# A change to a kernel

A Trainium2 kernel in raw Bass. Each change is traced through the code before it is run; then its result is given, and at the end why.

## The inputs

From the reference program:

~~~python
D_MODEL = 1024
BATCH = 1
SEQ = 128
DEPTH = 2
DEC_BATCH = 1
DEC_SEQ = 512
PAST_LEN = 128
GRID_W = 64
HEAD_DIM = 64
N_Q_HEADS = 8
N_KV_HEADS = 2
Q_PER_KV = N_Q_HEADS // N_KV_HEADS
ATTN_W = N_Q_HEADS * HEAD_DIM
KV_W = N_KV_HEADS * HEAD_DIM
WINDOW = 128
BLOCK = 128
ATTN_SCALE = 0.125
ROPE_THETA = 10000.0
NEG = -1e30
RWKV_HEADS = 4
RWKV_W = RWKV_HEADS * HEAD_DIM
DECAY_RANK = 64
ICLR_RANK = 64
GATE_RANK = 128
SHIFT_WIDTH = 3
DECAY_SCALE = 0.6065306597126334
GN_EPS = 64e-5
RWKV_IN_W = 3 * RWKV_W + GATE_RANK + 2 * DECAY_RANK + 2 * ICLR_RANK
RWKV_SPLITS = (RWKV_W, 2 * RWKV_W, 3 * RWKV_W, 3 * RWKV_W + GATE_RANK,
               3 * RWKV_W + GATE_RANK + 2 * DECAY_RANK)
FNET_GROUPS = 4
FNET_W = FNET_GROUPS * HEAD_DIM
MIX_W = ATTN_W + RWKV_W + FNET_W
IN_W = ATTN_W + 2 * KV_W + RWKV_IN_W + FNET_W
IN_SPLITS = (ATTN_W, ATTN_W + KV_W, ATTN_W + 2 * KV_W, ATTN_W + 2 * KV_W + RWKV_IN_W)
D_FF = -(-8 * D_MODEL // (3 * 256)) * 256
RMS_EPS = 1e-6
~~~

The reference program's inputs, by name, type and shape:

~~~text
x_prompt: float32 [1, 128, 1024]
x_sample: float32 [1, 512, 1024]
cache_k: float32 [1, 2, 128, 2, 64]
cache_v: float32 [1, 2, 128, 2, 64]
state_rwkv: float32 [1, 2, 2, 4, 64, 64]
c: float32 [1, 1024]
c_ctx: float32 [1024]
w_ada: float32 [2, 1024, 6144]
b_ada: float32 [2, 6144]
norm_mix_g: float32 [2, 1024]
norm_ffn_g: float32 [2, 1024]
w_in: float32 [2, 1024, 2176]
w_out: float32 [2, 1024, 1024]
attn_sink: float32 [2, 8]
rwkv_shift_w: float32 [2, 3, 1152]
rwkv_w0: float32 [2, 2, 256]
rwkv_w_up: float32 [2, 2, 64, 256]
rwkv_a0: float32 [2, 2, 256]
rwkv_a_up: float32 [2, 2, 64, 256]
rwkv_g_up: float32 [2, 128, 256]
rwkv_k_k: float32 [2, 256]
rwkv_k_a: float32 [2, 256]
rwkv_r_k: float32 [2, 4, 64]
rwkv_ln_g: float32 [2, 256]
rwkv_ln_b: float32 [2, 256]
ffn_w_in: float32 [2, 1024, 5632]
ffn_w_out: float32 [2, 2816, 1024]
norm_final_g: float32 [1024]
~~~

## The kernel

This version passes the check below. Parts that the changes do not touch are left out, as marked.

~~~python
import math
import numpy as np
import concourse.bass as bass
from concourse import mybir
from contextlib import ExitStack
D = 1024
NC_ = 128
NL = 512
T = NL + NC_
DEPTH = 2
KT = D // 128
DFF = 2816
# ... lines 13 to 27 left out
PARTS = ((0, 6), (6, 12), (12, 17), (17, 22))
# ... lines 29 to 32 left out
QW = T // 4
# ... lines 34 to 36 left out
def chunk_order():
    proj = [("rw", i) for i in range(5)] + [("q", 0), ("q", 1), ("k", 0), ("v", 0), ("fn", 0), ("fn", 1)]
    order = [(0, "ada", i) for i in range(4)]
    for l in range(DEPTH):
        ahead = [(l + 1, "ada", i) for i in range(8)] if l + 1 < DEPTH else []
# ... lines 42 to 52 left out
        order += wo[:2] + ahead[:2] + wo[2:3] + ahead[2:4] + wo[3:] + ahead[4:6]
# ... lines 54 to 56 left out
        order += ffn[:1] + ahead[6:] + ffn[1:]
# ... lines 58 to 82 left out
UNITS = split_units()
NUNIT = len(UNITS)
UNIT_OF = {x[0]: n for n, x in enumerate(UNITS)}
NPROJ = UNIT_OF[("out", 0)]
FFN0 = UNIT_OF[("gate", 0)]
# ... lines 88 to 180 left out
    def __init__(self, sem, per_layer, primed=0):
        self.sem, self.per, self.made, self.primed = sem, per_layer, 0, primed
# ... lines 183 to 185 left out
    def upto(self, l, n):
        assert l * self.per + n + self.primed > 0
        return l * self.per + n + self.primed
# ... lines 189 to 194 left out
        self.eng, self.sem, self.n = eng, sem, 0
# ... lines 196 to 201 left out
def build(nc, I, O):
# ... lines 203 to 209 left out
    with ctx:
# ... lines 211 to 235 left out
        mats = sb("mats", [128, 9, 128])
# ... lines 237 to 272 left out
        with ExitStack() as part:
            def sbp(name, shape):
                return part.enter_context(nc.sbuf_tensor(name, shape, f32r))
# ... lines 276 to 283 left out
        h_lo = sbr("h_lo", [128, KT, T])
# ... lines 285 to 296 left out
        ident, swapm, onesD, ones64, mean64 = (mats[:, i, :] for i in range(5))
# ... lines 298 to 312 left out
        rot = mixv(15366, T)
# ... lines 314 to 366 left out
        rate_sq = (e01[:, 0, :], rot)
# ... lines 368 to 376 left out
        ps = [PS[:, i, :] for i in range(8)]
# ... lines 378 to 395 left out
        wh_ready = sig("wh_ready", NUNIT)
        wl_ready = sig("wl_ready", NUNIT, primed=4)
# ... lines 398 to 406 left out
        sq_used = sig("sq_used", 2 * (KT - 1))
        sq_pair = sig("sq_pair", 6)
# ... lines 409 to 494 left out
        def unit_weights(l, u):
# ... lines 496 to 500 left out
            elif u == NPROJ:
                parts = [rows_[:, 0:2, :].rearrange("p a t -> p (a t)")[:, 0:nk * 128].rearrange("p (k c) -> p k c", k=nk)
                         for rows_ in (row_lo[:, 13:15, :], in_lo[:, 4:6, :])]
            else:
                if u < NPROJ:
                    flat = (win0, win1)[u % 2].rearrange("p i c -> p (i c)")
                elif u == FFN0 + 2:
                    flat = wsplit
                elif u < FFN0 + 2 * NPLAIN:
                    flat = UNIT_AT[u % 2]
                else:
                    flat = F2_AT[(u - FFN0 - 2 * NPLAIN) % KT % 3]
# ... lines 513 to 532 left out
        def fast_in(q):
            first, second, left, right = slice(0, 4), slice(4, 8), slice(0, TH), slice(TH, T)
# ... lines 535 to 538 left out
        KK_SUM = [ps[4][:, 128 + QW * t:128 + QW * t + QW] for t in range(2)]
# ... lines 540 to 563 left out
        def _(e):
            e.dma_start(crow[0:8, :], I["c"][0].rearrange("(a p) -> a p", p=128)).then_inc(ld_const, 16)
            e.dma_start(crow[8:16, :], I["c_ctx"].rearrange("(a p) -> a p", p=128)).then_inc(ld_const, 16)
            e.dma_start(mats[:, :, :], I["t_mats"]).then_inc(ld_const, 16)
# ... lines 568 to 592 left out
            for n, (l, kind, i) in enumerate(CHUNKS):
# ... lines 594 to 602 left out
                if n >= SLOTS:
# ... lines 604 to 606 left out
                    elif old[0] == "f1" and old[1] >= NPLAIN:
# ... lines 608 to 618 left out
                elif kind == "rw":
                    w_ = 256 if i < 4 else 128
                    e.dma_start(dst[:, :, 0:w_], src(I["w_in"], 768 + 256 * i, w_)).then_inc(done, 16)
                elif kind == "q":
# ... lines 623 to 626 left out
                elif kind in ("k", "v", "fn"):
                    c0 = {"k": 512, "v": 640, "fn": 1920 + 128 * i}[kind]
                    e.dma_start(dst[:, :, 0:128], src(I["w_in"], c0, 128)).then_inc(done, 16)
                elif kind == "wo":
# ... lines 631 to 634 left out
                                    wo[l, 256 * g:256 * g + 256, c0:c0 + 256].rearrange(
                                        "(k p) c -> p k c", p=64)).then_inc(done, 16)
                    e.dma_start(dst[:, 4:8, :], wo[l, 512:1024, c0:c0 + 256].rearrange(
                        "(k p) c -> p k c", p=128)).then_inc(done, 16)
                elif kind == "f1":
                    for g in range(2):
                        e.dma_start(dst[:, :, 128 * g:128 * g + 128],
                                    src(I["ffn_w_in"], DFF * g + 128 * i, 128)).then_inc(done, 16)
                else:
                    a, b = PARTS[i // 4]
                    c0 = 256 * (i % 4)
                    e.dma_start(ring[:, sl, 0:(b - a) * 256].rearrange("p (k c) -> p k c", k=b - a),
                                I["ffn_w_out"][l, 128 * a:128 * b, c0:c0 + 256].rearrange(
                                    "(k p) c -> p k c", p=128)).then_inc(done, 16)
            e.wait_ge(sp_done.sem, sp_done.upto(DEPTH - 1, 7 * NFAST))
            e.dma_start(grow, I["norm_final_g"].partition_broadcast(128)).then_inc(ld_grow, 16)
            for t in range(5):
                e.wait_ge(y_act if t % 2 else y_dve, t // 2 + 1)
                dst = O["y_s"][0, 128 * t:128 * t + 128, :] if t < 4 else O["y_p"][0]
                e.dma_start(dst, xo[:, t, :]).then_inc(y_stored, 16)
            e.wait_ge(y_stored, 80)
        @block.gpsimd
        def _(e):
            own = Own(e, pool_own)
            nc.gpsimd.memset(eps[:, 0:1], RMS_EPS).then_inc(mn_zero, 1)
            nc.gpsimd.memset(eps[:, 1:2], 1e-12).then_inc(mn_zero, 1)
            nc.gpsimd.memset(eps[:, 2:3], GN_EPS).then_inc(mn_zero, 1)
            nc.gpsimd.memset(ones[:, :], 1.0).then_inc(mn_zero, 1)
            nc.gpsimd.memset(csil[:, :, :], 0.0).then_inc(mn_zero, 1)
            params(e, 0)
            e.wait_ge(mn_zero, 5)
            e.wait_ge(xT_ps, 11)
            for l in range(DEPTH):
                def weight_low(u):
# ... lines 669 to 676 stand in the diff
                    e.dma_start(attmask[:, :], I["t_attmask"]).then_inc(ld_tab, 16)
                    e.dma_start(reset[:, :], I["t_reset"]).then_inc(ld_tab, 16)
                layer_before(e, l)
                nc.gpsimd.memset(raw[:, :, 0:1], 0.0)
                nc.gpsimd.memset(raw[:, :, 513:514], 0.0)
                nc.gpsimd.memset(raw[:, :, 642:643], 0.0).then_inc(pads_zero(), 1)
                def rate_raw(t):
                    e.wait_ge(conv_out.sem, conv_out.upto(l, 4))
                    nc.gpsimd.tensor_scalar(rate[t], ush[:, 2 + t, :], par[:, PR_KK + t:PR_KK + t + 1], None,
                                            MUL).then_inc(kk_raw(), 1)
                def bonus_raw(t):
                    nc.gpsimd.tensor_tensor(bon[t], ush[:, t, :], ush[:, 2 + t, :], MUL).then_inc(rk_raw(), 1)
                def bonus_weighted(t):
                    e.wait_ge(rk_raw.sem, rk_raw.upto(l, t + 1))
                    nc.gpsimd.tensor_scalar(bon[t], bon[t], par[:, PR_RK + t:PR_RK + t + 1], None,
# ... lines 692 to 698 stand in the diff
                        kind(t)
                e.wait_ge(ld_rope.sem, ld_rope.upto(l, 16))
                for r in range(5):
                    weight_low(UNIT_OF[("q", 2)] + r)
                    dst = qt[:, r, 0:NL] if r < 4 else kt[:, 0:NL]
                    e.wait_ge(rot_raw.sem, rot_raw.upto(l, r + 1))
                    nc.gpsimd.tensor_tensor(dst, raw[:, r % 2, 0:NL], rope[:, 0, :], MUL).then_inc(rot_cos(), 1)
                weight_low(NPROJ - 1)
                for t in range(2):
                    bonus_weighted(t)
                taken(e, l, ("kvT", 0))
                e.dma_start(O["new_k"][0, l].rearrange("s h d -> s (h d)"), kvout[:, :]).then_inc(kv_stored(16), 16)
                e.dma_start(O["new_v"][0, l].rearrange("s h d -> s (h d)"), vtok[:, 512:640]).then_inc(kv_stored(16), 16)
                def state_in(t):
                    e.wait_ge(s0_ps.sem, s0_ps.upto(l, 2 * t))
                    for d in range(2):
                        for g in range(2):
                            e.dma_start(s0in[0:64, d, 64 * g:64 * g + 64],
                                        I["state_rwkv"][0, l, d, 2 * t + g]).then_inc(ld_state[t](16), 16)
                def unit_diagonals(g):
                    for n, (p, ht, d, t) in enumerate(GROUPS[g]):
                        e.wait_ge(lp_sb.sem, lp_sb.upto(l, 4 * g + n + 1))
                        nc.gpsimd.tensor_tensor(E1D[p], LP[p][:, :, BA, :],
                                                eye64[:, :].unsqueeze(1).to_broadcast([128, 2, 64]), ADD).then_inc(
                                                    diag_sb(), 1)
                    for n, (p, ht, d, t) in enumerate(GROUPS[g]):
                        e.wait_ge(left_sb.sem, left_sb.upto(l, 24 * g + n + 1))
                        nc.gpsimd.tensor_tensor(D2[p][:, 1, :, :], D2[p][:, 0, :, :],
                                                eye64[:, :].unsqueeze(1).to_broadcast([128, 2, 64]), ADD).then_inc(
                                                    unit_sb(), 1)
                state_in(0)
                unit_diagonals(0)
                state_in(1)
                for g in range(1, 4):
# ... lines 733 to 740 left out
                def add_squares(la, which, k):
                    e.wait_ge(sq_ready.sem, sq_ready.upto(la, which * KT + k + 1))
                    nc.gpsimd.tensor_tensor(sq[:, 1, :], sq[:, 1, :], sq[:, 0, :], ADD).then_inc(sq_pair(), 1)
                for u in range(NPROJ, FFN0):
                    weight_low(u)
                    k = u - NPROJ - 2
# ... lines 747 to 750 left out
                for u in range(FFN0, NUNIT):
                    weight_low(u)
# ... lines 753 to 756 left out
        def _(e):
# ... lines 758 to 772 left out
            def quarters(out, w, k, n, v):
                for c in range(4):
                    last = mm(out[32 * c:32 * c + 32, 0:QW], w, v[:, QW * c:QW * c + QW], start=(k == 0), stop=(k == n - 1))
                return last
            def spread(lat, cx, v):
                for at, n, c in ((0, QW, 0), (QW, QW, 1), (2 * QW, QW, 2), (3 * QW, NL - 3 * QW, 3), (NL, NC_, 3)):
                    w = mats[:, 5 + c, :]
                    out = cx[:, at - NL:at - NL + n] if at >= NL else lat[:, at:at + n]
                    last = mm(out, w, v[:, at - QW * c:at - QW * c + n], start=True, stop=True)
                return last
            for l in range(DEPTH):
# ... lines 784 to 787 left out
                def chunk(name, of=None):
                    key = (l if of is None else of,) + name
# ... lines 790 to 794 left out
                def norm_part(la, which, k):
# ... lines 796 to 799 left out
                    done = sq_used if k < KT - 1 else nsum_ready
                    quarters(ps[5], onesD[:, 0:32], k, KT, sq[:, k % 2, :]).then_inc(
                        done(), 1)
                def pair_part(which, k):
                    if k < KT - 2 and k not in PAIR_ENDS:
                        return
                    la = l if which else l + 1
                    if k in PAIR_ENDS:
                        e.wait_ge(sq_pair.sem, sq_pair.upto(l, (0 if which else 3) + k // 2 + 1))
                        quarters(ps[5], onesD[:, 0:32], k - 1, KT, sq[:, 1, :]).then_inc(sq_used(2), 2)
                    else:
                        norm_part(la, which, k)
                def last_part(k):
                    if k in PAIR_ENDS:
                        e.wait_ge(sq_pair.sem, sq_pair.upto(l, 3 + k // 2 + 1))
                    else:
                        e.wait_ge(sq_ready.sem, sq_ready.upto(DEPTH, k + 1))
                    if k in PAIR_ENDS or k >= KT - 2:
                        for at, c0, step in ((0, 0, 128), (128, NL, 0)):
                            for c in range(4):
                                last = mm(ps[5][32 * c:32 * c + 32, at:at + 128], onesD[:, 0:32],
                                          sq[:, k % 2, c0 + step * c:c0 + step * c + 128],
                                          start=(k == 1 and at == 0), stop=(k == KT - 1), skip_group_check=True)
                        last.then_inc((sq_used if k < KT - 1 else nsum_ready).sem, 2 if k in PAIR_ENDS else 1)
                    if k >= 1:
                        e.wait_ge(xo_sb, k)
                    for t in range(5):
                        out = ps[4 + 2 * (k % 2)][:, 128 * t:128 * t + 128] if t < 4 else ps[7][:, 0:128]
                        last = tr(out, x[:, k, 128 * t:128 * t + 128], ident)
                    last.then_inc(xo_ps, 1)
                def warm(n, bank=6):
                    for _ in range(n):
                        mm(ps[bank][:, 0:256], ident, mats[:, 0:2, :], start=True, stop=True)
                def inverse(which):
                    lat, cx = begin(("inv", which))
                    e.wait_ge(rms_inv.sem, rms_inv.upto(l, which + 1))
# ... lines 836 to 843 stand in the diff
                    if j >= 2:
                        e.wait_ge(mrow_sb.sem, mrow_sb.upto(la, j - 1))
                    bank = ps[6 + j % 2]
                    w = [chunk(("ada", 2 * j + i), la)[:, 0:2048].rearrange("p (k c) -> p k c", k=KT) for i in range(2)]
                    for k in range(KT):
                        for c in range(4):
                            last = mm(bank[32 * c:32 * c + 32, 0:128], csil[:, k, :],
                                      w[c // 2][:, k, 128 * (c % 2):128 * (c % 2) + 128],
                                      start=(k == 0), stop=(k == KT - 1))
                    last.then_inc(ada_done(2), 2)
                def ada_cols(j, la):
                    e.wait_ge(mrow_sb.sem, mrow_sb.upto(la, j + 1))
                    bank, at = (ps[4], 8 * ADA_BLOCK[j]) if j < 4 else (ps[5], 8 * j) if j < 11 else (ps[7], 256)
                    last = mm(bank[:, at:at + 8], mrow[:, :],
                              ident.rearrange("p (g s) -> p g s", g=4)[:, :, 0:2], start=True, stop=True)
                    last.then_inc(mcol_ps(), 1)
                def unit(u, order, total, first=0):
                    name, ck, g, nk = UNITS[u]
                    if first == 0:
                        begin(name)
                        e.wait_ge(wl_ready.sem, wl_ready.upto(l, u + 1))
                    i, lat, cx = acc_item(name)
                    which = 0 if u < NPROJ else 1
                    hi, lo = ((in_hi, in_lo) if which == 0 else (h_hi, h_lo)) if name[0] != "f2" else (hid_hi, hid_lo)
                    if name[0] == "out":
                        hi, lo = row_hi, row_lo
                    w_hi, w_lo = unit_weights(l, u)[2:]
                    for n, (k, p) in enumerate(order, first):
                        if u in (0, FFN0) and p == 0:
                            e.wait_ge(h_ready.sem, h_ready.upto(l, which * KT + k + 1))
                        if u in (0, FFN0) and p == 2:
                            e.wait_ge(hl_ready.sem, hl_ready.upto(l, which * KT + k + 1))
                        if name[:2] == ("f2", 0) and p == 0:
                            e.wait_ge(hid_split.sem, hid_split.upto(l, PARTS[name[2]][0] + k + 1))
                        if u == NPROJ and p == 0:
                            e.wait_ge(row_high.sem, row_high.upto(l, ROW_AT[k] + 1))
                        if u == NPROJ and p == 2:
                            e.wait_ge(row_low.sem, row_low.upto(l, ROW_AT[k] + 1))
                        w = (w_lo if p == 1 else w_hi)[:, k, :]
                        v = (lo[:, ROW_LO[k], :] if lo is row_lo else lo[:, k, :]) if p == 2 else (
                            hi[k] if hi is row_hi else hi[:, k, :])
# ... lines 885 to 925 left out
                if l == 0:
# ... lines 927 to 931 left out
                    ada_rows(0, l)
# ... lines 933 to 935 left out
                    ada_rows(1, l)
                    inverse(0)
                    ada_cols(1, l)
                    warm(8)
# ... lines 940 to 946 left out
                if l > 0:
                    warm(4)
                if l > 0:
                    inverse(0)
                warm(4, 3 if l > 0 else 6)
                if l > 0:
                    first_two(0)
                else:
                    for k0 in (0, KT // 2):
# ... lines 956 to 959 left out
                        if k0 == 0:
                            ada_rows(2, l)
                            ada_rows(3, l)
# ... lines 963 to 968 left out
                ada_rows(4, l)
                for m in range(2, 9):
                    whole(UNIT_OF[("rw", m)])
                    if m % 2 == 0:
                        ada_cols(3 + m // 2, l)
                    if m % 2 == 1:
                        ada_rows(4 + m // 2, l)
# ... lines 976 to 981 left out
                whole(UNIT_OF[("q", 0)])
                whole(UNIT_OF[("q", 1)])
# ... lines 984 to 986 left out
                whole(UNIT_OF[("q", 2)])
                swap(1)
                whole(UNIT_OF[("q", 3)])
                swap(2)
                whole(UNIT_OF[("k", 0)])
                swap(3)
                whole(UNIT_OF[("v", 0)])
                swap(4)
                whole(UNIT_OF[("fn", 0)])
# ... lines 996 to 1000 left out
                ada_rows(8, l)
                fn1 = [(k, 2) for k in range(KT)] + [(k, p) for k in range(KT) for p in range(2)]
                unit(UNIT_OF[("fn", 1)], fn1[:KT], 3 * KT).then_inc(lo_read(), 1)
                ada_cols(8, l)
                unit(UNIT_OF[("fn", 1)], fn1[KT:14], 3 * KT, KT)
                e.wait_ge(kk_inv.sem, kk_inv.upto(l, 2))
                for t in range(2):
                    spread(*KINV[t], rate_sq[t][:, 0:QW]).then_inc(kinv_ps(), 1)
                unit(UNIT_OF[("fn", 1)], fn1[14:20], 3 * KT, 14)
# ... lines 1010 to 1013 left out
                unit(UNIT_OF[("fn", 1)], fn1[20:], 3 * KT, 20)
# ... lines 1015 to 1023 left out
                ada_rows(9, l)
# ... lines 1025 to 1053 left out
                ada_rows(10, l)
# ... lines 1055 to 1067 left out
                rows_of = (slice(0, 64), slice(64, 128))
# ... lines 1069 to 1072 left out
                def products(g, n):
# ... lines 1074 to 1076 left out
                    tiles = [(hd, rows_of[hd], rows_of[ck], rows_of[1 - ck],
                              slice(128 * t + 64 * ck, 128 * t + 64 * ck + 64)) for ck in range(2) for hd in range(2)]
# ... lines 1079 to 1085 left out
                def token_tiles(g, n):
# ... lines 1087 to 1092 left out
                    c = slice(128 * t, 128 * t + 128)
# ... lines 1094 to 1098 left out
                def score_products(m):
                    b, j = ATT[m]
                    at = 0
                    for kind, t, nt in key_runs(b):
                        w = 128 * nt
                        for g in range(2):
                            r = slice(64 * g, 64 * g + 64)
# ... lines 1106 to 1110 left out
                def attention(first, last_pair, items_before, scored, then):
# ... lines 1112 to 1147 left out
                    for m in range(first, last_pair + 2):
                        if m < last_pair and m >= first + scored:
                            scores(m)
                        if m == first == NATT_A:
                            ada_rows(11, l)
# ... lines 1153 to 1177 left out
                def recurrence(first, last_group, items_before, pairs_before):
# ... lines 1179 to 1193 left out
                    for g in range(first, last_group):
# ... lines 1195 to 1223 left out
                        def sides(there, i):
                            hd, ck, cs, os = halves[i]
                            return hd, (os if there else cs), cs, slice(64 * hd, 64 * hd + 64)
# ... lines 1227 to 1329 left out
                        def quads(n):
                            p, ht, d, t = group[n]
                            e.wait_ge(ug_sb.sem, ug_sb.upto(l, base + n + 1))
                            tiles = [(rows_of[hd], hd, ps[2 * p + ck], rows_of[ck], slice(64 * hd, 64 * hd + 64))
# ... lines 1334 to 1351 left out
                        for i, (p, ht, d, t, hf, ck) in enumerate(chain_steps(group)):
# ... lines 1353 to 1357 left out
                            if need is None and g == CTX_GROUP:
                                e.wait_ge(ctx_zero.sem, ctx_zero.upto(l, 1))
                            elif need is None:
# ... lines 1361 to 1383 left out
                            if g == len(GROUPS) - 1 and i in (6, 7):
                                e.wait_ge(y_sb.sem, y_sb.upto(l, base + 2))
                                unit(NPROJ, early[2 * (i - 6):2 * (i - 5)], 3 * KT, 2 * (i - 6))
# ... lines 1387 to 1391 left out
                ahead = l + 1 if l + 1 < DEPTH else None
# ... lines 1393 to 1397 left out
                for t in range(2):
                    lat, cx = post_begin(("mean", t))
                    both(lat, cx, mean64, 0, 1, ush[:, 2 + t, :]).then_inc(post_ready(), 1)
                unit(NPROJ, early[in_chain:n0], 3 * KT, in_chain)
                for t in range(2):
                    lat, cx = post_begin(("var", t))
                    e.wait_ge(ysq_ready.sem, ysq_ready.upto(l, t + 1))
                    quarters(lat, mean64[:, 48:80], 0, 1, e01[:, t, :]).then_inc(post_ready(), 1)
                unit(NPROJ, early[n0:], 3 * KT, n0)
                unit(NPROJ + 1, early[:n1], 3 * KT)
                for t in range(2):
                    lat, cx = post_begin(("vinv", t))
                    e.wait_ge(var_inv.sem, var_inv.upto(l, t + 1))
                    spread(lat, cx, e01[:, t, 0:QW]).then_inc(post_ready(), 1)
                for a, b, t in ((n1, n2, 0), (n2, n3, 1), (n3, len(early), None)):
                    unit(NPROJ + 1, early[a:b], 3 * KT, a)
                    if t is not None:
                        lat, cx = post_begin(("g", t))
                        both(lat, cx, lora[:, 2, 128 * t:128 * t + 128], 0, 1, ush[:, 6, :]).then_inc(post_ready(), 1)
                post_taken(e, l, ("g", 0))
                post_taken(e, l, ("g", 1))
                if ahead:
                    ada_rows(0, ahead)
                unit(NPROJ, late, 3 * KT, len(early))
                unit(NPROJ + 1, late, 3 * KT, len(early))
                for m in range(2, KT):
                    unit(NPROJ + m, early + late, 3 * KT)
                    pair_part(1, m - 2)
                    if ahead and m == 3:
                        ada_cols(0, ahead)
                        ada_rows(1, ahead)
                    if ahead and m == 5:
                        ada_cols(1, ahead)
                        ada_rows(2, ahead)
# ... lines 1432 to 1442 stand in the diff
                if ahead:
                    ada_cols(3, ahead)
                for u in range(FFN0 + 2, FFN0 + 2 * NPLAIN):
                    whole(u)
                for part in range(len(PARTS)):
                    for si in fast_pairs(part):
                        for q in range(7):
                            product(si, q)
                    for m in range(KT):
                        whole(UNIT_OF[("f2", m, part)])
                        if part == len(PARTS) - 1 and m > 0:
                            if ahead:
                                pair_part(0, m - 1)
                            else:
                                last_part(m - 1)
                if ahead:
                    warm(4)
                    pair_part(0, KT - 1)
                else:
                    last_part(KT - 1)
            e.wait_ge(root_done.sem, root_done.upto(DEPTH, 1))
            mm(ps[5][:, 256:260], rot[:, 0:128], mats[:, 5:9, 0], start=True, stop=True)
            mm(ps[5][:, 260:261], rot[:, 128:256], mats[:, 5, 0:1], start=True, stop=True).then_inc(rcol_ps, 1)
        @block.scalar
        def _(e):
            act = nc.scalar.activation
            e.wait_ge(c_ready, 1)
            act(csil_s[:, :], cvec[:, 0:16], ACT.Sigmoid).then_inc(c_ready, 1)
            for t in range(5):
                e.wait_ge(xT_ps, 2 * t + 2)
                act(x[:, 0:4, 128 * t:128 * t + 128], ps[4][:, :].rearrange("p (k t) -> p k t", k=4),
# ... lines 1474 to 1481 stand in the diff
            def norm_root(l, which):
                e.wait_ge(nsum_ready.sem, nsum_ready.upto(l, which + 1))
                act(rot[:, 0:QW], ps[5][:, 0:QW], ACT.Sqrt, bias=eps[:, 0:1]).then_inc(
                    root_done(), 1)
            def first_shift():
                for k in range(KT):
                    e.wait_ge(h_scaled.sem, h_scaled.upto(0, k + 1))
                    for s, (a, b) in enumerate(STREAMS):
                        last = act(in_hi[:, k, a:b], h[:, k, a:b], ACT.Identity, bias=mod[:, k, s:s + 1])
                    last.then_inc(h_ready(), 1)
            def norm_affine(l, which, k, dst):
                e.wait_ge(h_scaled.sem, h_scaled.upto(l, which * KT + k + 1))
                for s, (a, b) in enumerate(STREAMS):
                    last = act(dst[:, k, a:b], h[:, k, a:b], ACT.Identity, bias=mod[:, 24 * which + k, s:s + 1],
                               scale=gain[:, which, k, s:s + 1])
                return last
            def norm_high(l, which):
                dst = h_hi if which else in_hi
                def rounded(k):
                    e.wait_ge(h_full.sem, h_full.upto(l, which * (KT - DIRECT) + k - DIRECT + 1))
                    act(dst[:, k, :], h[:, k, :], ACT.Copy).then_inc(h_ready(), 1)
                for k in range(DIRECT):
                    norm_affine(l, which, k, dst).then_inc(h_ready(), 1)
                for k in range(DIRECT, KT):
                    norm_affine(l, which, k, h).then_inc(h_full(), 1)
                    if k > DIRECT:
                        rounded(k - 1)
                rounded(KT - 1)
            for q_ in range(2):
                e.wait_ge(xT_sb[q_], 5)
            for l in range(DEPTH):
                def ready(name):
                    i, lat, cx = acc_item(name)
                    e.wait_ge(acc_ready.sem, acc_ready.upto(l, i + 1))
                    return acc_free[i % 2], lat, cx
                layer_before(e, l)
                if l == 0:
                    for k in range(0, KT, 2):
                        if k >= 2:
                            e.wait_ge(sq_used.sem, sq_used.upto(0, k - 1))
                        act(sq[:, 0, :], x[:, k, :], ACT.Square).then_inc(sq_first[0], 1)
                norm_root(l, 0)
                if l > 0:
                    free, lat, cx = ready(("small", 0))
                    act(par[:, :], lat[:, 0:NPR], ACT.Copy).then_inc(free(), 1)
                    taken(e, l, ("small", 0))
                    act(omka[:, :], par[:, PR_KA:PR_KA + 2], ACT.Copy, scale=-1.0, bias=1.0).then_inc(par_ready(), 1)
                def weight_high(u, of=None):
                    name = UNITS[u][0]
                    if name[0] == "f2":
                        _, m, part = name
                        if m == 0:
                            e.wait_ge(bl_ready.sem, bl_ready.upto(l, 7 * fast_pairs(part)[-1] + S4_ + 1))
                        elif m < 3:
# ... lines 1536 to 1542 stand in the diff
                    act(hi, raw_w, ACT.Copy).then_inc(wh_ready(), 1)
                if l == 0:
                    weight_high(0)
                    weight_high(1)
                if l == 0:
                    first_shift()
                else:
                    norm_high(l, 0)
                e.wait_ge(pads_zero.sem, pads_zero.upto(l, 1))
                def ada_rows(j, la):
                    e.wait_ge(ada_done.sem, ada_done.upto(la, 2 * j + 2))
# ... lines 1554 to 1560 stand in the diff
                    act(raw[:, m % 2, 1:TH + 1], lat[:, 0:TH], ACT.Copy)
                    act(raw[:, m % 2, TH + 1:NL + 1], cx[:, 0:NL - TH], ACT.Copy)
                    act(raw[:, m % 2, NL + 2:T + 2], cx[:, NL - TH:TH], ACT.Copy)
                    w1 = par[:, PR_SHIFT + 9 + m:PR_SHIFT + 10 + m]
                    act(ush[:, m, 0:TH], lat[:, 0:TH], ACT.Copy, scale=w1)
                    act(ush[:, m, TH:T], cx[:, 0:TH], ACT.Copy, scale=w1).then_inc(free(), 1)
                    if m % 2 == 1:
                        ada_rows(4 + m // 2, l)
                def lora_sigmoid(kind, t):
                    for d in range(2):
                        if (kind, t) == ("a", 0):
                            e.wait_ge(a0_ps.sem, a0_ps.upto(l, d + 1))
                            free, (lat, cx) = a0_taken, KINV[d]
                        else:
                            free, lat, cx = ready((kind, t, d))
                        at = (PR_W0 if kind == "w" else PR_A0) + 2 * d + t
                        bias = par[:, at:at + 1]
                        dst = rate_at[t][:, d, :] if kind == "w" else h[:, 6 + d, :] if t == 0 else a1[:, d, :]
                        if (kind, t) == ("a", 1):
                            ready((kind, t, 1))
                        act(dst[:, 0:NL], lat[:, :], ACT.Sigmoid, bias=bias)
                        act(dst[:, NL:T], cx[:, 0:NC_], ACT.Sigmoid, bias=bias).then_inc(free(), 1)
                for r, name in enumerate((("q", 0), ("q", 1), ("q", 2), ("q", 3), ("k", 0))):
                    weight_high(UNIT_OF[name] + 2)
                    free, lat, cx = ready(name)
                    sc = 0.125 if r < 4 else 1.0
                    dst = qt[:, r, NL:T] if r < 4 else kt[:, NL:T]
                    if r < 2:
                        e.wait_ge(conv_out.sem, conv_out.upto(l, 9))
                    else:
                        e.wait_ge(rot_cos.sem, rot_cos.upto(l, r - 1))
                        e.wait_ge(swap_ps.sem, swap_ps.upto(l, r - 1))
                    act(raw[:, r % 2, 0:TH], lat[:, 0:TH], ACT.Copy, scale=sc)
                    act(raw[:, r % 2, TH:NL], cx[:, 0:NL - TH], ACT.Copy, scale=sc).then_inc(rot_raw(), 1)
# ... lines 1595 to 1600 left out
                weight_high(UNIT_OF[("v", 0)] + 2)
# ... lines 1602 to 1618 left out
                for t in range(2):
                    act(rate_sq[t][:, 0:QW], KK_SUM[t], ACT.Sqrt, bias=eps[:, 1:2]).then_inc(kk_root(), 1)
                ada_rows(8, l)
# ... lines 1622 to 1660 left out
                ada_rows(9, l)
                lora_sigmoid("w", 1)
                lora_sigmoid("a", 1)
                ada_rows(10, l)
# ... lines 1665 to 1674 left out
                def attention(first, last_pair):
# ... lines 1676 to 1692 left out
                    for m in range(first, last_pair + 1):
                        if m < last_pair:
                            pexp(m)
                        if m == first == NATT_A:
                            ada_rows(11, l)
# ... lines 1698 to 1702 left out
                def recurrence(first, last_group):
                    for g in range(first, last_group):
# ... lines 1705 to 1730 left out
                        def left_copy(rnd, n):
# ... lines 1732 to 1738 left out
                            elif rnd <= 3:
                                act((None, W_, W1)[rnd - 1][p], ps[2 * p][:, 0:128].rearrange("p (h t) -> p h t", h=2),
                                    ACT.Copy).then_inc(left_sb(), 1)
                            elif rnd <= 5:
# ... lines 1743 to 1763 left out
                        if g == 3:
                            row_split(ROW_EARLY[2])
                            row_split(ROW_EARLY[3])
                            weight_high(NPROJ)
# ... lines 1768 to 1771 left out
                weight_high(NPROJ + 1)
                weight_high(NPROJ + 2)
# ... lines 1774 to 1776 left out
                for t in range(2):
                    i, lat, cx = post_item(("var", t))
                    e.wait_ge(post_ready.sem, post_ready.upto(l, i + 1))
                    act(e01[:, t, 0:QW], lat[:, 0:QW], ACT.Sqrt, bias=eps[:, 2:3]).then_inc(post_free[i % 2](), 1)
                ahead = l + 1 if l + 1 < DEPTH else None
# ... lines 1782 to 1784 left out
                if ahead:
                    ada_rows(0, ahead)
                for k in range(KT):
                    if 0 < k and k + 2 < KT:
                        weight_high(NPROJ + k + 2)
                    elif k == KT - 1:
                        weight_high(FFN0)
                    taken(e, l, ("out", k))
                    norm_square(l, 1, k)
                    if ahead and k in (3, 5):
                        ada_rows(k // 2, ahead)
# ... lines 1796 to 1798 left out
                weight_high(FFN0 + 1)
                if ahead:
                    ada_rows(3, ahead)
                e.wait_ge(kv_stored.sem, kv_stored.upto(l, 32))
                norm_high(l, 1)
                weight_high(FFN0 + 2)
# ... lines 1805 to 1815 left out
                def block_high(si, q):
# ... lines 1817 to 1820 left out
                    elif part == 0 and n > 0:
                        e.wait_ge(acc_ready.sem, acc_ready.upto(l, ITEM_AT[("gate" if n < 3 else "up", 1)] + 1))
                    elif part > 0 and n < 2:
                        e.wait_ge(sp_done.sem, sp_done.upto(l, 7 * si))
                    elif part > 0:
                        e.wait_ge(acc_ready.sem, acc_ready.upto(l, ITEM_AT[("f2", 5 if n == 2 else 7, part - 1)] + 1))
                    n_ring, raw_b = fast_raw(l, si, q)
                    if n_ring is None:
# ... lines 1829 to 1850 left out
                weight_high(FFN0 + 3)
# ... lines 1852 to 1857 left out
                sum_high(S3_)
                sum_high(A22)
                block_high(0, 3)
                for part in range(len(PARTS)):
                    f2 = UNIT_OF[("f2", 0, part)]
                    final = part == len(PARTS) - 1
                    for si in fast_pairs(part):
                        ends = si == fast_pairs(part)[-1]
                        own_x, tile = ps[6 + si % 2], si + NPLAIN - PARTS[part][0]
                        if si >= 2:
                            e.wait_ge(hid_split.sem, hid_split.upto(l, si + 1))
                        product_copy(si, A11, E1[si % 2], own_x)
                        if si > fast_pairs(part)[0]:
                            pair_high(si - 1, tile - 1)
                        if si == 0:
                            block_high(0, 4)
                        block_ahead(si, A11, 5)
                        block_ahead(si, A12, 5)
                        left_or_right_silu(si, 1, E1[si % 2])
                        e.wait_ge(hid_split.sem, hid_split.upto(l, NPLAIN + si))
                        product_copy(si, S2_, E2, own_x)
                        block_ahead(si, S2_, 5)
                        product_copy(si, S1_, G5[:, :], ps[5])
                        block_ahead(si, S1_, 5)
                        if ends:
                            weight_high(f2)
                        block_ahead(si, S3_, 5)
                        block_ahead(si, S4_, 5)
                        left_or_right_silu(si, 3, E2)
                        block_ahead(si, A22, 5)
                    pair_high(si, tile)
                    weight_high(f2 + 1)
                    if final:
                        load_root_table()
# ... lines 1892 to 1902 stand in the diff
            e.wait_ge(nsum_ready.sem, nsum_ready.upto(DEPTH, 1))
            act(rot[:, 0:256], ps[5][:, 0:256], ACT.Sqrt, bias=eps[:, 0:1]).then_inc(root_done.sem, 1)
            e.wait_ge(rcol_sb, 1)
            e.wait_ge(xo_sb, KT)
            for t in (1, 3):
                act(xo[:, t, :], xo[:, t, :], ACT.Copy, scale=rcol[:, t:t + 1]).then_inc(y_act, 1)
        @block.vector
        def _(e):
            own = Own(e, dve_own)
            V = nc.vector
            for s in signals.values():
                if s.primed:
                    e.sem_inc(s.sem, s.primed)
            e.wait_ge(xT_ps, 1)
            V.tensor_copy(cvec[:, :], ps[6][:, 0:16]).then_inc(c_ready, 1)
            e.wait_ge(mn_zero, 5)
            e.wait_ge(c_ready, 2)
            V.tensor_tensor(csil[:, :, 0:2].rearrange("p k s -> p s k"), cvec[:, 0:16].rearrange("p (s k) -> p s k", s=2),
                            csil_s.rearrange("p (s k) -> p s k", s=2), MUL).then_inc(c_ready, 1)
            V.tensor_tensor(eye64[:, :], ident[:, 0:64], ident[:, 64:128], ADD)
            for t in range(5):
                e.wait_ge(xT_ps, 2 * t + 3)
                V.tensor_copy(x[:, 4:8, 128 * t:128 * t + 128],
                              ps[5][:, :].rearrange("p (k t) -> p k t", k=4)).then_inc(xT_sb[1], 1)
            def gains(l, which, part=0):
                k = slice(0, KT) if which else slice(4 * part, 4 * part + 4)
                n = 24 * which + 8
                g = par[:, (PR_NMIX, PR_NFFN)[which]:(PR_NMIX, PR_NFFN)[which] + 8][:, k].unsqueeze(2).to_broadcast(
                    [128, k.stop - k.start, 2])
                V.scalar_tensor_tensor(gain[:, which, k, :], mod[:, n + k.start:n + k.stop, :], 1.0, g,
                                       ADD, MUL).then_inc(gain_ready(), 1)
                e.wait_ge(gain_ready.sem, gain_ready.upto(l, 3 if which else part + 1))
            def mod_half(l, part):
                e.wait_ge(mcol_ps.sem, mcol_ps.upto(l, 2 * part + 2))
# ... lines 1937 to 1942 left out
            def norm_inverse(l, which):
                e.wait_ge(root_done.sem, root_done.upto(l, which + 1))
                V.reciprocal(rot[:, 0:QW], rot[:, 0:QW]).then_inc(rms_inv(), 1)
# ... lines 1946 to 2001 left out
            for k in range(1, KT, 2):
                if k >= 2:
                    e.wait_ge(sq_used.sem, sq_used.upto(0, k - 1))
# ... lines 2005 to 2007 left out
            for l in range(DEPTH):
# ... lines 2009 to 2051 left out
                def rope_row(r):
# ... lines 2053 to 2055 left out
                    V.tensor_tensor(rot[:, 0:NL], ps[6 + r % 2], rope[:, 1, :], MUL).then_inc(swap_read(), 1)
                    e.wait_ge(swap_read.sem, swap_read.upto(l, r + 1))
                    e.wait_ge(rot_cos.sem, rot_cos.upto(l, r + 1))
                    V.tensor_tensor(dst, dst, rot[:, 0:NL], ADD).then_inc(rot_done(), 1)
                def chunks(v):
                    return v.rearrange("p a (c t) -> p (a c) t", t=CH)
                def prep(t, step):
# ... lines 2063 to 2073 left out
                    elif step == "backward":
                        own.after(V.tensor_tensor_scan(sums[:, 1, :], reset[:, :], rates[:, 1, :], 0.0, MUL, ADD))
                    elif step == 1:
# ... lines 2077 to 2080 left out
                    elif step == 2:
                        own.after(V.tensor_copy(mid_[:, 1, :].unsqueeze(2), c1[:, :, 32:33]))
                    elif step == 3:
# ... lines 2084 to 2086 left out
                    elif step == 4:
                        own.after(V.tensor_tensor(mid_[:, 1, :], mid_[:, 1, :], end_[:, 1, :], ADD))
                        V.tensor_tensor(end_, end_, mid_, SUB).then_inc(cum_ready(), 1)
                    elif step == 5:
# ... lines 2091 to 2096 left out
                    elif step == 6:
                        own.after(V.tensor_scalar(k_, a_, par[:, PR_KA + t:PR_KA + t + 1], omka[:, t:t + 1], MUL, ADD))
                    elif step == 7:
                        own.after(V.tensor_tensor(k_, k_, ush[:, 2 + t:3 + t, :].to_broadcast([128, 2, T]), MUL))
                    elif step == 8:
                        own.after(V.tensor_tensor(a_, a_, H[:, 4:6, :], MUL))
                    elif step == 9:
                        own.after(V.tensor_tensor(H[:, K_:K_ + 2, :], H[:, 4:6, :], k_, MUL))
                    elif step == 10:
# ... lines 2106 to 2109 left out
                    elif step == 11:
                        for d, (to, of, at, edge) in enumerate(((slice(1, CH), slice(0, CH - 1), slice(1, CH), 0),
                                                                (slice(0, CH - 1), slice(1, CH), slice(0, CH - 1), CH - 1))):
                            out = H[:, A_ + d, :].rearrange("p (c t) -> p c t", t=CH)
                            full = H[:, R_ + d, :].rearrange("p (c t) -> p c t", t=CH)
                            V.tensor_tensor(out[:, :, to], full[:, :, of], by_chunk[:, :, at], MUL)
                            own.after(V.tensor_tensor(out[:, :, edge:edge + 1], back[:, d, :].unsqueeze(2),
                                                      by_chunk[:, :, edge:edge + 1], MUL))
                    elif step == 12:
                        V.tensor_tensor(H[:, R_:R_ + 2, :], H[:, R_:R_ + 2, :],
                                        ush[:, t:t + 1, :].to_broadcast([128, 2, T]), MUL).then_inc(ar_done(), 1)
                def rate_inverse(t):
                    e.wait_ge(kk_root.sem, kk_root.upto(l, t + 1))
                    V.reciprocal(rate_sq[t][:, 0:QW], rate_sq[t][:, 0:QW]).then_inc(kk_inv(), 1)
# ... lines 2124 to 2222 left out
                def recurrence(first, last_group):
                    for g in range(first, last_group):
# ... lines 2225 to 2237 left out
                        def right_copy(rnd, n):
# ... lines 2239 to 2246 left out
                            elif rnd in (2, 6):
# ... lines 2248 to 2254 left out
                        for rnd in range(2, 7):
# ... lines 2256 to 2265 left out
                            elif g == 3:
                                row_lower(ROW_EARLY[0])
                            elif g == 4:
# ... lines 2269 to 2273 left out
                        elif g == 3:
                            row_lower(ROW_EARLY[1])
                        elif g == 4:
                            row_lower(ROW_EARLY[3])
                            row_lower(ROW_EARLY[4])
                        def chain_factors(n):
                            p, ht, d, t = group[n]
                            e.wait_ge(qmn_ps.sem, qmn_ps.upto(l, base + n + 1))
                            c = slice(128 * t, 128 * t + 128)
# ... lines 2283 to 2295 left out
                        for i, (p, ht, d, t, hf, ck) in enumerate(steps):
# ... lines 2297 to 2311 left out
                            c = slice(128 * t, 128 * t + 128)
# ... lines 2313 to 2338 left out
                for t in range(2):
                    y = ush[:, 2 + t, :]
                    post_taken(e, l, ("var", t))
                    V.reciprocal(e01[:, t, 0:QW], e01[:, t, 0:QW]).then_inc(var_inv(), 1)
# ... lines 2343 to 2358 left out
                def turned(k):
                    e.wait_ge(ld_grow, 16)
                    e.wait_ge(xo_ps, k + 1)
                    c = slice(128 * k, 128 * k + 128)
# ... lines 2363 to 2502 left out
def tables():
    out = {}
    p = np.arange(128)
    mats = np.zeros((128, 9, 128), np.float32)
    mats[p, 0, p] = 1.0
    mats[p, 1, p ^ 16] = 1.0
    mats[:, 2, :] = 1.0 / D
    same_head = (p[:, None] // HD) == (p[None, :] // HD)
    mats[:, 3, :] = same_head
    mats[:, 4, :] = same_head / float(HD)
    for c in range(4):
        mats[32 * c, 5 + c, 0:HD] = 1.0
        mats[32 * c + 16, 5 + c, HD:128] = 1.0
    out["t_mats"] = mats
# ... lines 2517 to 2537 left out
    for g in range(2):
        o = slice(HD * g, HD * g + HD)
# ... lines 2540 to 2565 left out
    arrays, I, O = {}, {}, {}
# ... lines 2567 to 2569 left out
        I[name] = nc.dram_tensor("in_" + name, a.shape, f32, kind="ExternalInput").ap()
# ... lines 2571 to 2575 left out
~~~

## The check

Each version is built for the chip and then run in the instruction-level simulator with its race detector on. The run must end, and the outputs must be finite and agree with the reference within bounds. A version can fail by a data race, a semaphore race, a deadlock, NaN or inf, wrong values, a read of memory that it has not written, or a refusal by the build. The simulator fills memory that was never written with NaN and refuses most reads of bytes that still belong to an earlier tile. The race detector takes semaphore waits and drains, with what follows from them, as order. Queue order serves between TensorE's matmuls and transposes, except in the row-tile case below; on another engine it does not order a compute instruction's write after an earlier compute instruction's read, whatever the distance. It also counts as data races, when nothing orders them, two engines on one PSUM bank and 32-partition quadrant, reads included; two matmuls from different row tiles of one tiling mode into one bank and quadrant; and two Pool instructions in which different Q7 cores both read or both write the same 16 partitions, the cores being counted from each operand's start partition. A wait on an engine's compute instruction covers its earlier compute instructions. Most reads of SBUF or PSUM bytes last written under another tensor's name are refused, padding included.

## Change 1, to the kernel above

~~~diff
--- before.py
+++ after.py
@@ -669,8 +669,8 @@
                     _, raw_w, hi, lo = unit_weights(l, u)
                     e.wait_ge(wh_ready.sem, wh_ready.upto(l, u + 1))
                     nc.gpsimd.tensor_tensor(lo, raw_w, hi, SUB).then_inc(wl_ready(), 1)
-                weight_low(0)
-                weight_low(1)
+                for u in range(2 if l == 0 else 4):
+                    weight_low(u)
                 if l == 0:
                     e.dma_start(masks[:, :, :], I["t_masks"]).then_inc(ld_tab, 16)
                     e.dma_start(near[:, :, :, :], I["t_near"]).then_inc(ld_tab, 16)
@@ -692,7 +692,7 @@
                                             MUL).then_inc(rk_prod(), 1)
                 between = {UNIT_OF[("rw", 7)]: (rate_raw, 0), UNIT_OF[("rw", 8)]: (rate_raw, 1),
                            UNIT_OF[("q", 0)]: (bonus_raw, 0), UNIT_OF[("q", 1)]: (bonus_raw, 1)}
-                for u in range(2, UNIT_OF[("q", 2)]):
+                for u in range(2 if l == 0 else 4, UNIT_OF[("q", 2)]):
                     weight_low(u)
                     if u in between:
                         kind, t = between[u]
@@ -836,8 +836,9 @@
                     if l == 0 and which == 0:
                         spread(*FIRST_INV, rot[:, 0:QW]).then_inc(acc_ready(), 1)
                         return
-                    for c in range(4):
-                        last = mm(ps[5 + c // 2][:, QW * (c % 2):QW * (c % 2) + QW], mats[:, 5 + c, :], rot[:, 0:QW],
+                    for c in (0, 2, 1, 3):
+                        r = slice(64 * (c // 2), 64 * (c // 2) + 64)
+                        last = mm(ps[5 + c // 2][:, QW * (c % 2):QW * (c % 2) + QW], mats[r, 5 + c, :], rot[r, 0:QW],
                                   start=True, stop=True)
                     last.then_inc(acc_ready(), 1)
                 def ada_rows(j, la):
@@ -1432,11 +1433,14 @@
                 pair_part(1, KT - 2)
                 if ahead:
                     ada_cols(2, ahead)
-                    ada_rows(3, ahead)
+                    warm(2)
                 else:
                     warm(4)
                 pair_part(1, KT - 1)
-                warm(3)
+                if ahead:
+                    ada_rows(3, ahead)
+                else:
+                    warm(3)
                 inverse(1)
                 warm(4, 3)
                 first_two(FFN0)
@@ -1474,8 +1478,11 @@
                     ACT.Copy).then_inc(xT_sb[0], 1)
             e.wait_ge(mn_zero, 5)
             def norm_square(l, which, k):
-                if k >= 2:
-                    e.wait_ge(sq_used.sem, sq_used.upto(l, which * (KT - 1) + k - 1))
+                if k % 2:
+                    if k >= 2:
+                        e.wait_ge(sq_used.sem, sq_used.upto(l, which * (KT - 1) + k - 1))
+                elif k >= 2:
+                    e.wait_ge(sq_pair.sem, sq_pair.upto(l if which else l - 1, (0 if which else 3) + k // 2))
                 act(sq[:, k % 2, :], x[:, k, :], ACT.Square).then_inc(sq_ready() if l < DEPTH else sq_ready.sem, 1)
             def load_root_table():
                 act(root_table[:, :], eps[:, 0:1], ACT.Sqrt)
@@ -1536,7 +1543,7 @@
                             e.wait_ge(sp_done.sem, sp_done.upto(l, 7 * (fast_pairs(part)[-1] + 1)))
                         else:
                             e.wait_ge(acc_ready.sem, acc_ready.upto(l, ITEM_AT[("f2", m - 3, part)] + 1))
-                    elif u >= 2 and u not in (NPROJ + 2, FFN0 + 2):
+                    elif u >= 2 and u not in (NPROJ + 2, FFN0 + 2) and of is None:
                         e.wait_ge(acc_ready.sem, acc_ready.upto(l, ITEM_AT[UNITS[u - 2][0]] + 1))
                     key, raw_w, hi, lo = unit_weights(l if of is None else of, u)
                     landed(e, key)
@@ -1554,7 +1561,8 @@
                     e.wait_ge(mcol_ps.sem, mcol_ps.upto(la, j))
                     act(mrow[:, :], ps[6 + j % 2][:, 0:128], ACT.Copy).then_inc(mrow_sb(), 1)
                 for m in range(9):
-                    weight_high(m + 2)
+                    if l == 0 or m >= 2:
+                        weight_high(m + 2)
                     free, lat, cx = ready(("rw", m))
                     if m >= 2:
                         e.wait_ge(conv_out.sem, conv_out.upto(l, m - 1))
@@ -1892,11 +1900,14 @@
                     for m in range(KT):
                         if m + 2 < KT:
                             weight_high(f2 + m + 2)
-                        elif final and ahead:
-                            weight_high(m + 2 - KT, ahead)
+                        elif final and ahead and m == KT - 2:
+                            weight_high(0, ahead)
                         if final:
                             taken(e, l, ("f2", m, part))
                             norm_square(l + 1, 0, m)
+                        if final and ahead and m >= KT - 2:
+                            for u in (1, 2) if m == KT - 2 else (3,):
+                                weight_high(u, ahead)
                     if not final:
                         for n in range(5):
                             block_high(FAST[part + 1], n)
~~~

### Trace

**Step 1, the hunks in order.**
- Pool: `weight_low` for units 0..3 moves to the head of layer 1 (`wh_ready`, `wl_ready`). The later loop starts at 4 there.
- TensorE `inverse`: the contraction is cut to 64 rows of `mats` and `rot`, in order 0, 2, 1, 3, into `ps[5]` and `ps[6]`.
- TensorE: `ada_rows(3, ahead)` (`ps[7]`) moves behind `pair_part(1, KT - 1)`. `warm(2)` takes its old place and `warm(3)` stays only in the last layer.
- ScalarE `norm_square`: for even k >= 2 the wait becomes `sq_pair` instead of `sq_used`.
- ScalarE `weight_high`: no `acc_ready` wait when `of` is given.
- ScalarE layer 1: `weight_high(2)` and `weight_high(3)` leave the `rw` loop.
- ScalarE end of layer 0: unit 0 at m=6 before `taken`; units 1 and 2 after `norm_square(.., 6)`; unit 3 after m=7.

**Step 2, order of the `wh_ready` counts.** Layer 0 makes units 0 and 1, then m+2 = 2..10, and onward to `NUNIT`. The last f2 unit is `f2 + 7`, at m=5. Then come units 0, 1, 2, 3 of layer 1, which are counts `upto(1, 1..4)`. In layer 1, m=0 and m=1 make none, and m=2 makes unit 4. Pool takes 0..3, then 4 onward. Neither engine skips or repeats a count.

**Step 3, values of `inverse`.** `tables` sets `mats[32 * c, 5 + c, 0:HD]` and `mats[32 * c + 16, 5 + c, HD:128]`. The nonzero rows are 0/16, 32/48, 64/80 and 96/112. For c=0,1 the slice is 0:64, and for c=2,3 it is 64:128. Each keeps both of its nonzero rows, and the dropped rows multiply zero. Both operands start at the same partition, 0 or 64, as the Trainium skill's page on TensorE asks of a row tile. The sum is unchanged.

**Step 4, do two row tiles meet in a bank?** c=0 and c=1 use the upper rows and write `ps[5]`, at columns 0 and QW=160. c=2 and c=3 use the lower rows and write `ps[6]`. Adjacent instructions alternate tile and bank together, so no bank has two row tiles here. The increment sits on c=3; the same page states that matmuls start and complete in program order. The earlier norm sums in `ps[5]` contract over all 128 rows, a different mode, and `rms_inv` follows ScalarE's `norm_root` read of them.

**Step 5, banks of the moved `ada_rows(3)`.** j=3 gives `ps[6 + 1]`, bank 7, behind `mrow_sb.upto(la, 2)`. `ada_cols(2, ahead)` has already waited for `mrow_sb.upto(la, 3)`, so ScalarE has finished reading bank 6 before `warm(2)` writes it. `inverse(1)` writes banks 5 and 6, not 7.

**Step 6, can that move close a cycle?** ScalarE runs `weight_high(FFN0 + 1)`, then `ada_rows(3, ahead)`, then `norm_high(l, 1)`. It needs `nsum_ready` for `norm_root`, and `pair_part(1, KT - 1)` now gives that before the rows. The rows need the ada chunks 6 and 7, and `ffn[:1] + ahead[6:]` puts one ffn chunk in front of them. TensorE waits for no `norm_high` result before the rows, so the chain runs forward.

**Step 7, `sq[:, 0, :]` under the new wait.** For k=0, 2, 4 the reader is Pool: `sq[:, 1, :], sq[:, 1, :], sq[:, 0, :], ADD`, counted on `sq_pair`. TensorE skips these k (`k < KT - 2 and k not in PAIR_ENDS`). With `which` = 1, k=2 waits for 1, k=4 for 2 and k=6 for 3, each the pair that read the previous even square. With `which` = 0, the call is `norm_square(l + 1, 0, m)`, so `l - 1` returns the issuing layer and the counts are 4, 5, 6 of 6. This matches `pair_part` and `last_part`, and the final norm too: DEPTH - 1.

**Step 8, odd squares and the ends.** `sq[:, 1, :]` is read by TensorE, and odd k keeps `sq_used`: k=3 waits for 2, k=7 for 6, with `sq_used(2), 2` per pair. TensorE reads `sq[:, 0, :]` at k=6; the overwrite by k=0 of another norm follows `norm_root`, which waits for `nsum_ready`. The old `sq_used` wait itself depended on `sq_pair` in TensorE, so the new wait is reached no later and adds no cycle.

**Step 9, chunks for units 2 and 3.** Each of `rw` chunks 0..3 carries 256 columns, two units, so units 2 and 3 take `rw` chunk 1. `landed(e, key)` still precedes the copy. By m=6 ScalarE has made every layer-0 high part, so Pool can free those slots. Most of the slot code is left out.

**Step 10, the dropped wait.** Called with `of`, the old expression would be `acc_ready.upto(l, ITEM_AT[...] + 1)` with l=0, a count long reached. Dropping it loses no order. The order lost is the one at layer 1, where `weight_high(2)` waited for unit 0 of that layer.

**Step 11, does unit 2 overwrite unit 0?** The printed arm is `flat = (win0, win1)[u % 2]`, which names `win0` for both 0 and 2. If both layer-1 units came through it at one offset, ScalarE would write over a high part that Pool and TensorE still need: a data race. However, this arm stands under an `else` of a chain whose first `if` (in lines 496 to 500) is left out, and the split of `flat` is left out as well. The function takes `l`, so a separate place for the first units of a later layer is possible. The printed lines cannot settle the address.

**Step 12, what the placement suggests.** Unit 0 comes after `taken` of f2 item 5, units 1 and 2 after item 6, unit 3 after item 7. That staggering fits places released by finishing f2 items, and Pool's four early low parts need four places at once. It supports separate homes without proving them. From m=2, unit 4 still waits for `acc_ready` of unit 2 and unit 5 for unit 3.

**Step 13, layer-1 neighbours.** `ready(("rw", m))` has its own `acc_ready` wait, so removing the two `weight_high` calls leaves the reads of the accumulators ordered. TensorE's `unit` waits for `wl_ready.upto(l, u + 1)`, now met sooner.

**Step 14, weighing.** The row tiles, the square counts, the bank move and the weight counts hold by printed lines. The riskiest new access is the early write of units 2 and 3; `wh_ready` and `wl_ready` order its producers and consumers, but its address is unseen. If it fails, it should be by a data race there. The expectation is a pass, with that doubt kept.

Verdict before the run: it passes the check (chance of passing: 66 in 100).

### Result

The version passed the check. It also gave the right result on a Trainium2 chip.

## Why change 1 passed

A near version failed with a data race:

~~~text
RaceCondition: Single-core race (core 0)
READ(h_lo) without proper synchronization with prior op WRITE(h_lo) which is Activation instruction #810, but this READ is only synchronized with Activation instructions through #809.
Prior Instruction I-19416 : ACT Activation wait:S[w_ready3]>=480 out=[dt.float32r@h_lo_set+2560:[[5120, 128], [1, 1024]]] in=[dt.float32@ring_set+6272:[[8192, 128], [256, 8], [1, 128]], 0, 1, 0] func=ActivationFunctionType.Copy  update:S[wh_ready]++1
[cut]
~~~

From that version to this one:

~~~diff
--- before.py
+++ after.py
@@ -1901,11 +1901,12 @@
                         if m + 2 < KT:
                             weight_high(f2 + m + 2)
-                        elif final and ahead:
-                            weight_high(m + 2 - KT, ahead)
+                        elif final and ahead and m == KT - 2:
+                            weight_high(0, ahead)
                         if final:
                             taken(e, l, ("f2", m, part))
                             norm_square(l + 1, 0, m)
                         if final and ahead and m >= KT - 2:
-                            weight_high(m + 4 - KT, ahead)
+                            for u in (1, 2) if m == KT - 2 else (3,):
+                                weight_high(u, ahead)
                     if not final:
                         for n in range(5):
~~~

The easiest place to break is the pairing of counts. Pool's `weight_low(u)` waits for `wh_ready.upto(l, u + 1)`, a bare count, so ScalarE must finish layer-1 units in the order 0, 1, 2, 3. In the passing version `weight_high(0, ahead)` at m=6, then `for u in (1, 2) if m == KT - 2 else (3,):` after `norm_square`, gives exactly that order. The rule comes from the code.

The near version called `weight_high(m + 2 - KT, ahead)` before `taken` and `weight_high(m + 4 - KT, ahead)` after `norm_square`. At m=6 that makes 0 and 2, at m=7 it makes 1 and 3: order 0, 2, 1, 3. Unit 1 then brings the third count, while Pool takes it at the second.

The message fits. The write reads the ring at 6272 = 3 * 2048 + 128 with step 256: the second half of a 256-column chunk in slot 3, so an odd unit. It is #810, and the reader is covered only through #809, likely the copy of unit 2 just before. The reader is unnamed; likely it is Pool's subtraction for unit 1.

The trace in hindsight. The forecast was right. Step 2 decided it: "Then come units 0, 1, 2, 3 of layer 1" is the order that the near version broke.



Steps 11 and 12 rested on left-out lines and a guess. The pass settles, for the simulator, that the early copies of units 2 and 3 overwrite nothing still needed. The near version's message shows one early odd unit, likely unit 1, with its high part in `h_lo` at 2560, 1024 elements per partition; the homes of the other three stay unprinted. The trace called that address the riskiest access, whereas the near failure lay in the order of counts, which step 2 had closed. Step 4's row tiles also ran correctly on the chip.

To carry over. When work is moved ahead between two engines that share one counting semaphore, write out the producer's order of increments unit by unit and match it to the count each consumer waits for. A right total with two units swapped leaves one read unordered.
